# A change to a kernel

A Trainium2 kernel in raw Bass. Each change is traced through the code before it is run; then its result is given, and at the end why.

## The inputs

From the reference program:

~~~python
D_MODEL = 1024
BATCH = 1
SEQ = 512
DEPTH = 1
N_META = 16
BLOCK = 128
LEAD = BLOCK
FOX_HD = 64
FOX_HEADS = D_MODEL // FOX_HD
FOX_W = FOX_HEADS * FOX_HD
RET_HEADS = 4
RET_DK = D_MODEL // (2 * RET_HEADS)
RET_DV = 2 * RET_DK
RET_QK = RET_HEADS * RET_DK
RET_V = RET_HEADS * RET_DV
D_FF = ((8 * D_MODEL // 3 + 127) // 128) * 128
IN_SIZES = (FOX_W, FOX_W, FOX_W, FOX_HEADS, RET_QK, RET_QK, RET_V, RET_V, D_MODEL, D_MODEL)
N_IN = sum(IN_SIZES)
IN_SPLITS = [int(s) for s in np.cumsum(IN_SIZES)[:-1]]
EPS = 1e-6
GN_EPS = 1e-5
ROPE_BASE = 10000.0
FORGET_BIAS_INIT = 3.0
NEG = -1e30
_first_inputs = first_inputs
_narrow_inputs = first_inputs
DEPTH_2 = 2
GRID_W = 64
CTX_LEN = 256
HEAD_DIM = 64
NA_HEADS = 6
NA_WIN_R = 8
NA_WIN_C = 16
SG_GROUPS = 4
SG_CHUNK = 128
GQA_Q_HEADS = 6
GQA_KV_HEADS = 2
Q_BLOCK = 128
ROPE_THETA = 10000.0
D_A = NA_HEADS * HEAD_DIM
D_B = SG_GROUPS * HEAD_DIM
D_C = GQA_Q_HEADS * HEAD_DIM
D_MIX = D_A + D_B + D_C
N_MOD = 6
def setup_inputs(seed=0):
    out = dict(first_inputs(seed))
    for name, value in second_inputs(seed + 1).items():
        if name != "x":
            out[name + "_2"] = value
    return out
def setup_inputs(seed=0):
    import zlib
    import numpy as np
    out = dict(_drawn_inputs(seed))
    spreads = {}
    factors = {'b_mod_2': 4.01,
     'rpb_2': 34.637,
     'b_s_2': 35.327,
     'g_sgu_2': 39.426,
     'g_q_2': 8.0,
     'g_k_2': 8.0,
     'g_out_2': 8.0}
    for name, (base, spread) in spreads.items():
        noise = np.random.default_rng([zlib.crc32(name.encode()), seed]).standard_normal(out[name].shape)
        drawn = base * np.exp(spread * noise) if base else spread * noise
        out[name] = jnp.asarray(drawn.astype(out[name].dtype))
    for name, factor in factors.items():
        out[name] = (out[name] * factor).astype(out[name].dtype)
    return out
~~~

## The kernel

This version passes the check below. Parts that the changes do not touch are left out, as marked.

~~~python
import concourse.bass as bass
from concourse import mybir
import numpy as np
F32 = mybir.dt.float32
F32R = mybir.dt.float32r
BF16 = mybir.dt.bfloat16
U16 = mybir.dt.uint16
ACT = mybir.ActivationFunctionType
ALU = mybir.AluOpType
AX = mybir.AxisListType.X
D = 1024
KT = 8
# ... lines 13 to 15 left out
T1 = NMETA + TX
# ... lines 17 to 22 stand in the diff
VEC = {}
_n = 0
# ... lines 25 to 31 stand in the diff
MODS = [(l, m) for l in range(2) for m in range(24)]
# ... lines 33 to 37 left out
    def did(self, *keys):
        self.n += self.step
        for k in keys:
            self.at[k] = self.n
        return self.sem, self.step
    def here(self, key):
        self.at[key] = self.n
    def of(self, key):
        return self.sem, self.at[key] if self.known else 0
# ... lines 47 to 49 left out
    def then_inc(self, sem, step):
        return self
class Count:
# ... lines 53 to 56 left out
    def activation(self, *a, **k):
        return Counted()
# ... lines 59 to 70 left out
    def reciprocal(self, *a, **k):
        return Counted()
# ... lines 73 to 77 left out
        return Counted()
# ... lines 79 to 84 stand in the diff
        self.nc, self.A, self.out = nc, A, out
        self.order, self.bank_of, self.slot, self.before, self.opened = [], {}, {}, {}, {}
        self.mm = Signal(nc.alloc_semaphore("matmuls"))
# ... lines 88 to 90 left out
        self.dve = Signal(nc.alloc_semaphore("vector_results"))
# ... lines 92 to 98 left out
        self.PS = nc.alloc_psum_tensor("PS", [128, 8, 512], F32)
# ... lines 100 to 105 left out
        if key not in self.loads:
# ... lines 107 to 127 left out
        self.RS, p = at("RS", [128, 3, 528], F32, p)
        self.SM, p = at("SM", [128, 112], F32, p)
# ... lines 130 to 155 left out
        self.AG, p = at("AG", [128, 4, 4, 2], F32, p)
        self.AY, p = at("AY", [128, 2, 4, 4], F32, p)
# ... lines 158 to 231 left out
    def vec(self, name, k=0):
        a = VEC[name][0] + k
        return self.V[:, a:a + 1]
# ... lines 235 to 241 left out
    def psb(self, b, n=512, p=128):
        return self.PS[0:p, b, 0:n]
    def psb2(self, b, a, z, p=128):
        return self.PS[:, :, :].rearrange("p b n -> p (b n)")[0:p, b * 512 + a:b * 512 + z]
    def bank(self, key):
        return self.bank_of[key]
    def fence(self, name):
        return [(s, ("bar", name)) for s in (self.mm, self.act, self.dve, self.pool)]
    def plans(self):
        vec, mod = self.vec, self.mod
# ... lines 252 to 297 left out
    def fox_rs(self, which, m, i):
        n = FOX_CH[which][i][1]
        t = (self.RS, self.RS2)[fox_slot(which, m, i)]
        return t[:, 0, 0:n], t[:, 1, 0:n], self.RS[:, 2, 0:n]
    def qk_out(self, l, s, c):
        dst, nm, m, chs, g, mul = qk_item(l, s)
# ... lines 304 to 306 left out
    def qk_third(self, l, s, c):
        c0, n = self.norms[f"a{l}"].chunks[c]
        dst, nm, m, chs, g, mul = qk_item(l, s)
        t = {"QA": self.QA, "KA": self.KA, "QC": self.QC, "KC": self.KC}[dst]
        return t[:, m, c0 - 16:c0 - 16 + n]
    def zvar(self, l):
        return self.SM[:, 48:60].rearrange("p (i c) -> p i c", c=2)[:, 0:6 - 2 * l, 1]
# ... lines 314 to 316 left out
class Norm:
    def __init__(self, p, id, chunks, scale, bias, dst, off, XC, SQ, PA, ready, needs):
        self.id, self.chunks, self.scale, self.bias, self.dst, self.off = id, chunks, scale, bias, dst, off
        self.XC, self.SQ, self.PA, self.ready, self.needs, self.p = XC, SQ, PA, ready, needs, p
        self.rms = bias is None
        self.eps = 1e-6 / ALPHA ** 2 if id[0] in "bd" else 1e-6
    def n(self, i):
        return self.chunks[i][1]
# ... lines 325 to 342 left out
    def rs(self, i, j):
        a = 264 * (i % 2)
        return self.p.RS[:, j, a:a + self.n(i)]
# ... lines 346 to 365 left out
TWO = [(0, 264), (264, 264)]
LAT = [(16, 512)]
# ... lines 368 to 370 left out
FOX_CH = {"q": LAT, "k": TWO}
# ... lines 372 to 378 left out
QK_ITEMS = [("QC", "qc", 0, "gq", 0.125), ("QA", "qa", 0, None, 0.125), ("KC", "kc", 0, "gk", 1.0),
# ... lines 380 to 398 left out
def fox_before(which, m, i):
    n = FOX_ORDER.index((which, m, i)) - 2
    return FOX_ORDER[n] if n >= 0 else None
def stacked_fox(p, h):
    return [(p.act, ("sk_twice", h)), (p.pool, ("sq_low", h)), (p.pool, ("sk_low", h)), (p.dve, ("sk_low", h))]
def qk_item(l, s):
    dst, nm, m, g, mul = QK_ITEMS[s]
# ... lines 406 to 420 left out
def qk_means(l):
    return [(t, c) for s in range(14) for t, f, c in qk_steps(l, s) if f == "mean"]
# ... lines 423 to 447 left out
    for N in norms:
# ... lines 449 to 561 left out
    def __init__(self, n, h, i, half, blocks, ready, out, add=(), bias=None):
        self.n, self.h, self.i, self.half, self.blocks, self.ready = n, h, i, half, blocks, ready
        self.out, self.add, self.bias, self.hooks = out, add, bias, []
class FoxUnits:
    def __init__(self, p):
        self.p, self.id, self.l, self.Pb, self.PT, self.units = p, "fox", None, p.Pb, p.PT, []
# ... lines 568 to 588 left out
class LatentUnits:
    def __init__(self, p, l):
        self.p, self.id, self.l, self.Pb, self.PT, self.units = p, f"l{l}", l, p.PbA, p.PTA, []
        self.last, self.out_by = {}, {}
        nz = 6 - 2 * l
# ... lines 594 to 639 left out
class Engine:
# ... lines 641 to 655 left out
    def ahead(self):
        order, before = self.p.order, self.p.before
# ... lines 658 to 681 left out
class TensorE(Engine):
    def begin(self, e):
        super().begin(e)
        self.mark, self.bank, self.free, self.divided = self.p.mm, 0, [[] for _ in range(8)], False
        self.empty, self.held, self.closed, self.events = self.p.slot_numbers("base"), {}, set(), {}
        self.parts, self.turn = {}, {}
    def take(self, key, *freed, n=1, part=None):
        if self.divided:
            of = self.parts[part]
            b = of[self.turn[part] % len(of)]
            self.turn[part] += 1
        else:
            if n == 2 and self.bank % 2:
                self.bank += 1
            b = self.bank % 8
            self.bank = (b + n) % 8
        for i in range(b, b + n):
            for s, k in self.free[i]:
                self.e.wait_ge(*s.of(k))
            self.free[i] = []
        self.free[b] = list(freed)
        if n == 2:
            self.free[b + 1] = list(freed)
        self.p.bank_of[key] = b
        return b
# ... lines 707 to 711 left out
        self.divided, self.bank = False, 0
# ... lines 713 to 739 left out
    def lin(self, name, idx, kt, X, off, chunks, key, freed, ready=None, first=0):
# ... lines 741 to 755 left out
    def lin_tok(self, name, g, X, tiles, key, freed, ready=None):
# ... lines 757 to 775 left out
    def tile_item(self, name, idx, kt, X, off, at, key, freed, first, last, ready=None, start=0):
# ... lines 777 to 796 left out
    def step(self, what, *a):
# ... lines 798 to 846 left out
        elif what == "qk":
            l, s, first, last, c = a
            N = p.norms[f"a{l}"]
            dst, nm, m, chs, g, mul = qk_item(l, s)
# ... lines 851 to 884 left out
    def mean(self, N, i):
        p, e = self.p, self.e
        b = self.take(("mean", N.id, i), (p.act, ("mean", N.id, i)))
        for g in (0, 1):
            for k in range(4 * g, 4 * g + 4):
                for s, x in N.ready(i, k):
# ... lines 891 to 900 stand in the diff
    def centre(self, N, i):
        self.total(N, "mu", i, (self.p.dve, ("xs", N.id, i, 1)))
    def square(self, N, i):
# ... lines 904 to 906 left out
        b = self.take(("square", N.id, i), (p.act, ("square", N.id, i)))
        for g in (0, 1):
            e.wait_ge(*p.act.of(("sq", N.id, i, g)))
            x = self.quarter_sums(b, lambda k: N.sq4(i, g)[:, k, :], g, N.n(i))
        x.then_inc(*p.mm.did(("square", N.id, i)))
    def root_sum(self, N, i):
        self.total(N, "var", i, (self.p.dve, ("eps", N.id, i)))
    def ret_turn(self, s):
        p = self.p
        nm, m, chs = ret_item(s)
        for c, (c0, n) in enumerate(chs):
            self.rope(p.PRM, p.rot(s, c), n, ("r", s, c), [(p.act, ("rot", s, c))])
    def rope(self, perm, src, n, key, ready):
        p, e = self.p, self.e
        b = self.take(("rope", *key), (p.dve, ("sin", *key)))
        for s, x in ready:
            e.wait_ge(*s.of(x))
        e.matmul(p.psb(b, n), perm, src, start=True, stop=True).then_inc(*p.mm.did(("rope", *key)))
    def features(self, src, tiles, cols, key, freed, ready=None):
# ... lines 926 to 968 left out
    def ret_out(self, u):
# ... lines 970 to 972 left out
        e.wait_ge(*p.dve.of(("rs", u)))
# ... lines 974 to 1008 left out
    def project(self, which, m, i, k0, k1):
# ... lines 1010 to 1017 left out
        if k0 == 0:
            self.half_bank = self.take(("pr", which, m, i), (p.act, ("pr", which, m, i)))
        for k in range(k0, k1):
            t = self.mm3(p.psb(self.half_bank, n), wh[:, k * 128:k * 128 + 128], wl[:, k * 128:k * 128 + 128],
# ... lines 1022 to 1025 left out
                self.finished(u)
    def root(self, which, m, i):
        p, e = self.p, self.e
        n = FOX_CH[which][i][1]
        b = self.take(("ms", which, m, i), (p.dve, ("ms", which, m, i)))
        e.wait_ge(*p.act.of(("psq", which, m, i)))
        e.matmul(p.psb(b, n), p.BLK, p.SQT[:, fox_slot(which, m, i), 0:n], start=True, stop=True).then_inc(
            *p.mm.did(("ms", which, m, i)))
    def attention(self, A):
# ... lines 1035 to 1104 left out
    def head_mean(self, l, s, c):
        p, e = self.p, self.e
        o = qk_item(l, s)
        c0, n = o[3][c]
        b = self.take(("hm", l, s, c), (p.dve, ("hm", l, s, c)))
        e.wait_ge(*p.act.of(("hsq", l, s, c)))
        e.matmul(p.psb(b, n), p.BLK, p.SQA[:, qk_slot(l, s, c), 0:n], start=True, stop=True).then_inc(
            *p.mm.did(("hm", l, s, c)))
    def projections(self, l):
        p, e = self.p, self.e
        for s in range(3, 14):
            if s < 10:
                dst, nm, m, chs, g, mul = qk_item(l, s)
# ... lines 1118 to 1146 left out
            self.features(p.OT, tiles, (3, 4, 5, 6, 7, 0, 1, 2), ("of", l, ci), lambda f: (p.dve, ("of", l, ci, f)),
                          lambda f: [(p.scaled_by(f)[0], ("scaled", l, tiles[-1], p.scaled_by(f)[1]))])
# ... lines 1149 to 1160 left out
        self.run(p.sequences[3])
# ... lines 1162 to 1168 stand in the diff
        e.wait_ge(*p.w_arrived(i))
        if p.before[i] is not None:
            e.wait_ge(*p.mm.of(("w", p.before[i])))
# ... lines 1172 to 1189 left out
    def step(self, what, *a):
# ... lines 1191 to 1237 left out
        elif what == "qk":
            l, s, first, last, c = a
            dst, nm, m, chs, g, mul = qk_item(l, s)
            self.begin_tile(f"w2_{nm}", (l, m), 1024, first)
            e.wait_ge(*p.mm.of(("qk3", l, s, c)))
            e.activation(p.qk_third(l, s, c), p.psb(p.bank(("qk3", l, s, c)), 256), ACT.Copy,
                         scale=mul if g is None else 1.0).then_inc(
# ... lines 1245 to 1248 left out
    def mod_copy(self, n):
# ... lines 1250 to 1254 left out
        e.activation(p.MT[:, n % 2, :], p.psb(p.bank(("msum", n))), ACT.Copy).then_inc(
            *p.act.did(("msum", n)))
    def evacuate(self, N, kind, key, i):
        p, e = self.p, self.e
        x, before = self.partial_sum(N, kind, i)
        e.wait_ge(*p.mm.of((key, N.id, i)))
        if before:
            e.wait_ge(*p.mm.of(before))
        e.activation(N.PA[:, x, 0:N.n(i)], p.psb(p.bank((key, N.id, i)), N.n(i)), ACT.Copy, scale=32.0).then_inc(
            *p.act.did((key, N.id, i)))
    def squares(self, N, i):
        p, e = self.p, self.e
        for g in (0, 1):
            if N.rms:
# ... lines 1269 to 1271 left out
            else:
# ... lines 1273 to 1282 stand in the diff
        for s, x in N.needs:
            e.wait_ge(*s.of(x))
        for g in (0, 1):
            if N.rms:
                e.wait_ge(*p.dve.of(("xn", N.id, i, 4 * g + 3)))
            else:
                e.wait_ge(*p.dve.of(("xn", N.id, i, g)))
                for k in range(4 * g, 4 * g + 4):
                    e.activation(N.xc(i, k), N.xc(i, k), ACT.Identity, bias=N.bias(k, c),
                                 scale=N.scale(k, c)).then_inc(*p.act.did(("end", N.id, i, k)))
# ... lines 1293 to 1296 left out
    def silu(self, f, j, c):
        p, e = self.p, self.e
# ... lines 1299 to 1304 stand in the diff
        p, e = self.p, self.e
        ci = sum(1 for j0, nj in CH if j0 <= j) - 1
# ... lines 1307 to 1311 left out
    def rotated(self, s, c):
# ... lines 1313 to 1315 left out
        e.activation(p.rot(s, c), p.psb(p.bank(("rot", s, c)), n), ACT.Copy).then_inc(*p.act.did(("rot", s, c)))
    def retention(self):
# ... lines 1318 to 1328 left out
        for u in range(17):
            if u < 16 and u % 2 == 0:
                m = u // 2
                self.lin("w_rg", (m,))
# ... lines 1333 to 1338 stand in the diff
                h, i = divmod(u - 1, 4)
                e.wait_ge(*p.mm.of(("ro", u - 1)))
                e.wait_ge(*p.dve.of(("gstat", h, i)))
# ... lines 1342 to 1349 stand in the diff
        for i in range(1, n, 2):
            e.wait_ge(*p.mm.of((*key, i)))
            e.activation(dst[:, i, base:base + 256], p.psb(p.bank((*key, i)), 256), ACT.Copy).then_inc(
                *p.act.did((*key, i)))
    def fox(self):
# ... lines 1355 to 1358 left out
        for c, (c0, n) in enumerate(TWO):
            e.wait_ge(*p.mm.of(("ff", c)))
            e.activation(z[:, c0:c0 + n], p.psb(p.bank(("ff", c)), n, 16), ACT.Identity,
                         bias=p.vec("bf")[0:16]).then_inc(*p.act.did(("ff", c)))
# ... lines 1363 to 1368 stand in the diff
        self.project("q", 0, 0, 0, 8)
# ... lines 1370 to 1386 left out
        for f in range(8):
            e.wait_ge(*p.mm.of(("ya", f)))
            e.activation(p.YA[:, f, :], p.psb(p.bank(("ya", f))), ACT.Copy).then_inc(*p.act.did(("ya", f)))
# ... lines 1390 to 1397 left out
    def project(self, which, m, i, k0, k1):
# ... lines 1399 to 1410 left out
        e.activation(o, p.psb(p.bank(("pr", which, m, i)), n), ACT.Copy).then_inc(*p.act.did(("pr", which, m, i)))
        e.wait_ge(*p.act.of(("pr", which, m, i)))
        before = fox_before(which, m, i)
        if before:
            e.wait_ge(*p.mm.of(("ms", *before)))
        e.activation(p.SQT[:, fox_slot(which, m, i), 0:n], o, ACT.Square).then_inc(*p.act.did(("psq", which, m, i)))
        if i == len(chs) - 1:
            self.finished(self.half)
# ... lines 1419 to 1426 stand in the diff
        q, k = p.Q[r0:r0 + 64, m % 2, :], p.K[r0:r0 + 64, m % 2, :]
        o = 64 - r0
        e.wait_ge(*p.dve.of(("scale", "q", m, 0)))
        e.wait_ge(*p.dve.of(("scale", "k", m, 1)))
        if h >= 2:
            e.wait_ge(*p.mm.of(("a", "fox", 4 * h - 5)))
        e.activation(p.QS[r0:r0 + 64, s, :], q, ACT.Copy).then_inc(*p.act.did(("sq_high", h)))
# ... lines 1434 to 1439 stand in the diff
# ... lines 1440 to 1444 left out
    def exp(self, A, u):
# ... lines 1446 to 1452 left out
        e.activation(A.Pb[:, u % 3, 0:n], p.psb2(p.bank(("a", A.id, u)), 0, n), ACT.Exp,
                     bias=p.SM[:, u % 4:u % 4 + 1], accum_out=p.SM[:, 4 + u % 4:5 + u % 4]).then_inc(
# ... lines 1455 to 1487 left out
    def mix(self):
        p, e = self.p, self.e
        for br, (wg, wo, Y, S, G) in enumerate((("w_ga", "w_of", p.YAs, p.YA, p.GT),
# ... lines 1491 to 1493 left out
            for m in range(8):
                self.lin(wg, (m,))
                self.lin(wo, (m,))
# ... lines 1497 to 1502 stand in the diff
# ... lines 1503 to 1508 left out
    def projections(self, l):
        p, e = self.p, self.e
        for s in range(3, 14):
            if s < 10:
                dst, nm, m, chs, g, mul = qk_item(l, s)
# ... lines 1514 to 1519 left out
            if s < 10:
                for c, (c0, n) in enumerate(chs):
                    e.wait_ge(*p.mm.of(("qk", l, s, c)))
                    e.activation(p.qk_out(l, s, c), p.psb(p.bank(("qk", l, s, c)), n), ACT.Copy,
                                 scale=mul if g is None else 1.0).then_inc(*p.act.did(("qk", l, s, c)))
            elif s < 12:
                self.values_out(p.VA, ("va", l, s - 10), 6, (s - 10) * 256)
            else:
# ... lines 1528 to 1533 stand in the diff
# ... lines 1534 to 1537 left out
    def head_square(self, l, s, c):
# ... lines 1539 to 1541 left out
        before = qk_before(l, s, c)
        if before:
# ... lines 1544 to 1552 stand in the diff
        nq = 768 - 256 * l
        n = HEADS.index(h)
# ... lines 1555 to 1568 left out
        e.activation(p.KSA[o:o + 64, s, :], k, ACT.Copy).then_inc(*p.act.did(("sk_twice", l, h)))
# ... lines 1570 to 1577 stand in the diff
        A = p.latent_units[l]
# ... lines 1579 to 1582 left out
        e.activation(p.SQ3[:, 0:z - a], p.OT[:, i, a:z], ACT.Square,
                     accum_out=p.SM[:, 32 + 6 * g + i:33 + 6 * g + i]).then_inc(*p.act.did(("gsq", l, i, g)))
# ... lines 1585 to 1591 stand in the diff
        e.wait_ge(*p.dve.of(("grecip", l, 6)))
        e.activation(o, o, ACT.Copy, scale=p.SM[:, 72 + 6 * g + i:73 + 6 * g + i]).then_inc(
# ... lines 1594 to 1601 left out
    def output(self, l):
        p, e = self.p, self.e
        nz = 6 - 2 * l
# ... lines 1605 to 1608 left out
        for ci in (1, 0) if l == 0 else (0,):
            c0, n = QS[l][ci]
            for f in (3, 4, 5, 6, 7, 0, 1, 2):
                e.wait_ge(*p.mm.of(("of", l, ci, f)))
                e.activation(p.O[0][:, f, c0 - 16:c0 - 16 + n], p.psb(p.bank(("of", l, ci, f)), n), ACT.Copy,
                             scale=p.vec(f"gout{l}", f)).then_inc(*p.act.did(("of_high", l, ci, f)))
    def program(self, e):
        self.begin(e)
        p = self.p
        e.dma_start(p.V[:, :], p.A["vec"]).then_inc(*p.const_in.did())
        e.dma_start(p.CF[:, :, :], p.A["cf"]).then_inc(*p.const_in.did())
# ... lines 1620 to 1625 stand in the diff
        self.fox()
# ... lines 1627 to 1633 left out
class VectorE(Engine):
    def begin(self, e):
        super().begin(e)
        self.mark = self.p.dve
# ... lines 1638 to 1711 left out
    def mod_turn(self, n):
# ... lines 1713 to 1715 left out
        for j, (l, m) in enumerate(self.mod_tiles(n)):
            other, x = (ALU.mult, 1.0 / ALPHA) if m // 8 in (2, 5) else (ALU.add, 1.0 if m // 8 in (1, 4) else 0.0)
            e.tensor_scalar(p.MOD[:, l, m, :], p.psb2(b, 2 * j, 2 * j + 2), p.vec(f"bmod{l}", m), x, ALU.add,
                            other).then_inc(*p.dve.did(("mod", l, m)))
# ... lines 1720 to 1727 stand in the diff
        e.wait_ge(*dve.of((*key, 2)))
        e.scalar_tensor_tensor(y, t, 1.5 * mul, y, ALU.add, ALU.mult).then_inc(*dve.did((*key, 3)))
        e.wait_ge(*dve.of((*key, 3)))
    def centre(self, N, i):
# ... lines 1732 to 1734 left out
        for g in (0, 1):
            e.tensor_tensor(N.xc4(i, g), N.h4(i, g), N.wide(p.psb(b, N.n(i)), i), ALU.subtract).then_inc(
                *p.dve.did(("xs", N.id, i, g)))
# ... lines 1738 to 1747 stand in the diff
        if N.rms:
            for k in range(8):
                e.scalar_tensor_tensor(N.xc(i, k), N.h(i, k), N.scale(k, 0), y, ALU.mult, ALU.mult).then_inc(
                    *p.dve.did(("xn", N.id, i, k)))
        else:
            for g in (0, 1):
                e.tensor_tensor(N.xc4(i, g), N.xc4(i, g), N.wide(y, i), ALU.mult).then_inc(
                    *p.dve.did(("xn", N.id, i, g)))
# ... lines 1756 to 1759 left out
    def gated(self, f, j, c):
# ... lines 1761 to 1764 left out
        e.tensor_tensor(x, x, p.psb(p.bank(("fb", f.tag, j, c)), f.chunks[c][1]), ALU.mult).then_inc(
# ... lines 1766 to 1799 left out
    def rope(self, n, col, sin, rt, key, ready):
# ... lines 1801 to 1804 left out
        e.tensor_tensor(rt, p.psb(p.bank(("rope", *key)), n), sin[:, 1, col:col + n], ALU.mult).then_inc(
# ... lines 1806 to 1811 left out
    def values_out(self, dst, key, n, base, meta=False):
        p, e = self.p, self.e
        for i in range(0, n, 2):
            rows = NMETA if meta and i == 0 else 128
            e.wait_ge(*p.mm.of((*key, i)))
            e.tensor_copy(dst[0:rows, i, base:base + 256], p.psb(p.bank((*key, i)), 256, rows)).then_inc(
# ... lines 1818 to 1846 left out
    def ret_scores(self, u):
# ... lines 1848 to 1850 left out
        e.wait_ge(*p.mm.of(("rs", u)))
# ... lines 1852 to 1858 left out
        e.tensor_tensor(p.SS[0:NMETA, u % 2, 4, :], p.psb2(b, 512, 640, NMETA), p.DT[0:NMETA, h, a:a + 128],
                        ALU.mult).then_inc(*p.dve.did(("rs", u)))
    def ret_norm(self, u):
# ... lines 1862 to 1864 left out
        e.bn_stats(p.ST[:, u % 4, 0:6], p.psb(p.bank(("ro", u)), 256)).then_inc(*p.dve.did(("gstat", h, i)))
        e.wait_ge(*p.dve.of(("gstat", h, i)))
        e.bn_aggr(p.AG[:, h, i, :], p.ST[:, u % 4, 0:6]).then_inc(*p.dve.did(("gaggr", h, i)))
        if i < 3:
# ... lines 1869 to 1876 stand in the diff
            e.tensor_scalar(yt, yt, p.AG[:, h, j, 0:1], y[:, j:j + 1], ALU.subtract, ALU.mult).then_inc(
                *p.dve.did(("gn", h, j)))
    def fox(self):
# ... lines 1880 to 1887 left out
        e.wait_ge(*p.act.of("ln"))
        e.wait_ge(*dve.of("f2"))
        e.reciprocal(u_, u_).then_inc(*dve.did("f3"))
# ... lines 1891 to 1931 left out
    def fox_step(self, m, f, *a):
        if f == "project":
# ... lines 1934 to 1941 stand in the diff
            self.stack(2 * m + a[0])
# ... lines 1943 to 1949 left out
    def project(self, which, m, i, k0, k1):
        if i == 0 and k0 == 0:
            self.half = self.get("w_f" + which, (m,), 1024)
        if k1 == 8 and i == len(FOX_CH[which]) - 1:
            self.finished(self.half)
# ... lines 1955 to 1971 stand in the diff
        o = p.fox_raw(which, m, i)
        e.wait_ge(*p.pool.of(("refined", which, m, i)))
        e.scalar_tensor_tensor(o, o, p.vec("f" + which), r, ALU.mult, ALU.mult).then_inc(
            *p.dve.did(("scale", which, m, i)))
# ... lines 1976 to 1983 left out
    def maximum(self, A, u):
# ... lines 1985 to 1990 left out
        if d.bias is not None:
            e.wait_ge(*p.pool.of(("bias", A.id, d.h)))
            e.tensor_tensor(p.psb2(b, 0, 512), p.psb2(b, 0, 512), d.bias, ALU.add).then_inc(
# ... lines 1994 to 1997 left out
        e.tensor_reduce(p.SM[:, u % 4:u % 4 + 1], p.psb2(b, 0, d.n), AX, ALU.max, negate=True).then_inc(
            *p.dve.did(("max", A.id, u)))
    def sums(self, A, u):
# ... lines 2001 to 2004 left out
        e.reciprocal(p.SM[:, 8 + 2 * (u % 4):9 + 2 * (u % 4)], p.SM[:, 4 + u % 4:5 + u % 4]).then_inc(
            *p.dve.did(("rc", A.id, u)))
    def outputs(self, A, u):
# ... lines 2008 to 2011 left out
        e.tensor_scalar(d.out, p.psb2(p.bank(("c", A.id, u)), 64 * d.half, 64 * d.half + 64),
                        p.SM[:, 8 + 2 * (u % 4):9 + 2 * (u % 4)], None, ALU.mult).then_inc(*p.dve.did(("o", A.id, u)))
# ... lines 2014 to 2034 left out
        for br, (wg, wo, Y, S, G) in enumerate((("w_ga", "w_of", p.YAs, p.YA, p.GT),
                                                ("w_gb", "w_or", p.YBs, p.YB, p.GT2))):
# ... lines 2037 to 2050 left out
                e.tensor_tensor(p.M1[:, m, :], p.M1[:, m, :], g, ALU.add).then_inc(*p.dve.did(("both", br, m)))
# ... lines 2052 to 2056 left out
    def projections(self, l):
        p, e = self.p, self.e
        for s in range(3, 14):
            if s < 10:
                dst, nm, m, chs, g, mul = qk_item(l, s)
# ... lines 2062 to 2070 left out
    def tick(self, l, s):
        p = self.p
        for t, f, c in qk_steps(l, s):
            if f == "mean":
                self.head_mean(l, t, c)
            elif f == "scale":
# ... lines 2077 to 2082 left out
                self.rope_add(p.qk_out(l, t, c), p.RTA[:, 0, 0:512], ("x", l, t))
# ... lines 2084 to 2090 stand in the diff
        p, e = self.p, self.e
# ... lines 2092 to 2098 stand in the diff
        p, e = self.p, self.e
# ... lines 2100 to 2117 left out
    def gate_norm(self, l):
        p, e = self.p, self.e
        nz = 6 - 2 * l
        for i in range(nz):
            st = p.SM[:, 32 + 6 * (i % 2):38 + 6 * (i % 2)]
            e.bn_stats(st, p.ZV[:, i, :]).then_inc(*p.dve.did(("zst", l, i)))
            e.wait_ge(*p.dve.of(("zst", l, i)))
# ... lines 2125 to 2132 stand in the diff
        e.tensor_scalar(zv, zv, p.SM[:, 48 + 2 * i:49 + 2 * i], p.SM[:, 60 + i:61 + i], ALU.subtract,
                        ALU.mult).then_inc(*p.dve.did(("zs", l, i)))
    def gating(self, l, i):
# ... lines 2136 to 2138 left out
        for g in range(4):
            e.scalar_tensor_tensor(p.OT[:, i, 384 + g * 64:448 + g * 64], p.psb2(b, g * 64, g * 64 + 64),
                                   p.vec(f"bs{l}", g), p.ZU[:, i, g * 64:g * 64 + 64], ALU.add,
                                   ALU.mult).then_inc(*p.dve.did(("zg", l, i, g)))
    def group_root(self, l, a, z):
        p, e = self.p, self.e
        nz = 6 - 2 * l
        for g in range(a // 6, z // 6):
            x = p.SM[:, 32 + 6 * g:32 + 6 * g + nz]
            e.wait_ge(*p.act.of(("gsq", l, nz - 1, g)))
# ... lines 2149 to 2155 stand in the diff
        self.fence(f"qkv{l}")
# ... lines 2157 to 2159 left out
    def output(self, l):
        p, e = self.p, self.e
        nz = 6 - 2 * l
        self.group_root(l, 0, 6)
        for i in range(nz):
            o = p.OT[:, i, 0:384]
            e.tensor_scalar(o, o, p.SM[:, 72 + i:73 + i], None, ALU.mult).then_inc(*p.dve.did(("scaled", l, i, 0)))
# ... lines 2167 to 2170 left out
                e.scalar_tensor_tensor(p.O[1][:, f, c0 - 16:c0 - 16 + n], p.psb(p.bank(("of", l, ci, f)), n),
                                       p.vec(f"gout{l}", f), p.O[0][:, f, c0 - 16:c0 - 16 + n].bitcast(F32),
                                       ALU.mult, ALU.subtract).then_inc(*p.dve.did(("of", l, ci, f)))
    def program(self, e):
# ... lines 2175 to 2179 left out
        e.tensor_copy(p.SC[:, :, 0:2], p.SM[:, 80:96].rearrange("p (k c) -> p k c", c=2)).then_inc(*p.dve.did("c"))
# ... lines 2181 to 2190 left out
class PoolE(Engine):
    def begin(self, e):
        super().begin(e)
        self.mark = self.p.pool
# ... lines 2195 to 2258 left out
    def fox_step(self, m, f, *a):
        if f == "refine":
            self.refine(a[0], m, a[1])
        elif f == "stack":
            self.stack(2 * m + a[0])
    def refine(self, which, m, i):
        p, e = self.p, self.e
# ... lines 2266 to 2272 stand in the diff
        e.tensor_tensor(y, y, x, ALU.mult).then_inc(*p.pool.did((*k, 1)))
        e.wait_ge(*p.pool.of((*k, 1)))
        e.tensor_scalar(y, y, -0.5 * mul, 1.5 * mul, ALU.mult, ALU.add).then_inc(*p.pool.did((*k, 2)))
        e.wait_ge(*p.pool.of((*k, 2)))
        e.tensor_tensor(r, r, y, ALU.mult).then_inc(*p.pool.did(("refined", which, m, i)))
# ... lines 2278 to 2350 left out
    def bias_add(self, A, h):
# ... lines 2352 to 2356 left out
        e.tensor_tensor(b, b, p.BM[:, :], ALU.add).then_inc(*p.pool.did(("bias", A.id, h)))
# ... lines 2358 to 2363 left out
    def group_scale(self, l, i):
# ... lines 2365 to 2368 left out
        e.tensor_scalar(o, o, p.SM[:, 78 + i:79 + i], None, ALU.mult).then_inc(*p.pool.did(("scaled", l, i, 1)))
# ... lines 2370 to 2473 left out
def _layout(i):
# ... lines 2475 to 2526 left out
    v = np.zeros((128, NVEC), np.float32)
    def put(name, arr):
        s, n = VEC[name]
        v[:, s:s + n] = arr
    pick = np.zeros((128, 2), np.float32)
# ... lines 2532 to 2537 stand in the diff
    put("bgate", cols(i["b_gate"][0]))
    put("retgn", cols(i["ret_gn"][0]))
    put("fq", np.tile(i["fox_q_norm"][0], 2)[:, None])
    put("fk", np.tile(i["fox_k_norm"][0], 2)[:, None])
    put("bf", np.pad(i["b_forget"][0], (0, 112))[:, None])
    put("c", np.stack([cols(i["c_2"][0]), cols(i["c_ctx_2"])], 2).reshape(128, 16))
    for l in range(2):
        put(f"bmod{l}", cols(i["b_mod_2"][l]))
        put(f"gq{l}", np.tile(i["g_q_2"][l], 2)[:, None])
        put(f"gk{l}", np.tile(i["g_k_2"][l], 2)[:, None])
# ... lines 2548 to 2566 left out
~~~

## The check

Each version is built for the chip and then run in the instruction-level simulator with its race detector on. The run must end, and the outputs must be finite and agree with the reference within bounds. A version can fail by a data race, a semaphore race, a deadlock, NaN or inf, wrong values, a read of memory that it has not written, or a refusal by the build. The simulator fills memory that was never written with NaN and refuses most reads of bytes that still belong to an earlier tile. The race detector takes semaphore waits and drains, with what follows from them, as order. Queue order serves between TensorE's matmuls and transposes, except in the row-tile case below; on another engine it does not order a compute instruction's write after an earlier compute instruction's read, whatever the distance. It also counts as data races, when nothing orders them, two engines on one PSUM bank and 32-partition quadrant, reads included; two matmuls from different row tiles of one tiling mode into one bank and quadrant; and two Pool instructions in which different Q7 cores both read or both write the same 16 partitions, the cores being counted from each operand's start partition. A wait on an engine's compute instruction covers its earlier compute instructions. Most reads of SBUF or PSUM bytes last written under another tensor's name are refused, padding included.

## Change 1, to the kernel above

~~~diff
--- before.py
+++ after.py
@@ -17,6 +17,7 @@
 NFF = 22
 CH = [(0, 8), (8, 7), (15, 7)]
 ALPHA = (2 * 2) ** 0.25
+EPS = [1e-6, 1e-6 / ALPHA ** 2, 1e-5, 0.0]
 BASE = 16512
 TOP = 188256
 NW, AHEAD = 4, 1
@@ -25,7 +26,8 @@
 for _name, _w in [("ffn1", 8), ("mix", 8), ("ffn2", 8), ("bgate", 16), ("retgn", 8), ("fq", 1), ("fk", 1),
                   ("bf", 1), ("c", 16), ("bmod0", 48), ("bmod1", 48), ("gq0", 1), ("gk0", 1), ("gq1", 1),
                   ("gk1", 1), ("gout0", 8), ("gout1", 8), ("ln1g0", 8), ("ln1g1", 8), ("ln1b0", 8),
-                  ("ln1b1", 8), ("ln2g0", 8), ("ln2g1", 8), ("ln2b0", 8), ("ln2b1", 8), ("bs0", 4), ("bs1", 4), ("sum", 2)]:
+                  ("ln1b1", 8), ("ln2g0", 8), ("ln2g1", 8), ("ln2b0", 8), ("ln2b1", 8), ("bs0", 4), ("bs1", 4), ("sum", 2),
+                  ("eps", 4)]:
     VEC[_name] = (_n, _w)
     _n += _w
 NVEC = _n
@@ -79,6 +81,8 @@
     def dma_start(self, *a, **k):
         return Counted()
     def wait_ge(self, *a, **k):
+        return None
+    def preload_act_table_set(self, *a):
         return None
 class Shared:
     def __init__(self, nc, A, out):
@@ -891,10 +895,10 @@
                     e.wait_ge(*s.of(x))
             x = self.quarter_sums(b, lambda k: N.h(i, 4 * g + k), g, N.n(i))
         x.then_inc(*p.mm.did(("mean", N.id, i)))
-    def total(self, N, kind, i, freed):
+    def total(self, N, kind, i, *freed):
         p, e = self.p, self.e
         x, before = self.partial_sum(N, kind, i)
-        b = self.take((kind, N.id, i), freed)
+        b = self.take((kind, N.id, i), *freed)
         e.wait_ge(*p.act.of(("mean" if kind == "mu" else "square", N.id, i)))
         e.matmul(p.psb(b, N.n(i)), p.ONES, N.PA[:, x, 0:N.n(i)], start=True, stop=True).then_inc(
             *p.mm.did((kind, N.id, i)))
@@ -1162,7 +1166,7 @@
 class ScalarE(Engine):
     def begin(self, e):
         super().begin(e)
-        self.mark = self.p.act
+        self.mark, self.logs, self.row = self.p.act, False, {}
     def split(self, i):
         p, e = self.p, self.e
         cols = p.order[i][2]
@@ -1273,10 +1277,23 @@
                 e.wait_ge(*p.dve.of(("xs", N.id, i, g)))
             e.activation(N.sq4(i, g), N.h4(i, g) if N.rms else N.xc4(i, g), ACT.Square).then_inc(
                 *p.act.did(("sq", N.id, i, g)))
+    def log_tables(self):
+        if not self.logs:
+            self.e.preload_act_table_set("natural_log_exp_and_others")
+            self.logs = True
+    def guess(self, y, x, eps, key):
+        e, act = self.e, self.p.act
+        self.log_tables()
+        e.activation(y, x, ACT.Ln, bias=self.p.vec("eps", EPS.index(eps))).then_inc(*act.did((*key, "ln")))
+        e.wait_ge(*act.of((*key, "ln")))
+        e.activation(y, y, ACT.Exp, scale=-0.5).then_inc(*act.did(key))
     def root_norm(self, N, i):
         p, e = self.p, self.e
-        e.wait_ge(*p.dve.of(("eps", N.id, i)))
-        e.activation(N.rs(i, 1), N.rs(i, 0), ACT.Sqrt).then_inc(*p.act.did(("sqrt", N.id, i)))
+        e.wait_ge(*p.mm.of(("var", N.id, i)))
+        if i % 2 in self.row:
+            e.wait_ge(*p.dve.of(self.row[i % 2]))
+        self.row[i % 2] = ("xn", N.id, i, 7 if N.rms else 1)
+        self.guess(N.rs(i, 1), p.psb(p.bank(("var", N.id, i)), N.n(i)), N.eps, ("guess", N.id, i))
     def apply(self, N, i):
         p, e = self.p, self.e
         c = N.cond(i)
@@ -1299,6 +1316,7 @@
         e.wait_ge(*p.mm.of(("fa", f.tag, j, c)))
         if j:
             e.wait_ge(*p.pool.of(("hid", f.tag, j - 1, c)))
+        self.logs = False
         e.activation(f.tm(c), p.psb(p.bank(("fa", f.tag, j, c)), f.chunks[c][1]), ACT.Silu).then_inc(
             *p.act.did(("silu", f.tag, j, c)))
     def hidden_high(self, f, j, c):
@@ -1333,6 +1351,7 @@
                 if u == 0:
                     self.fence("rot")
                 e.wait_ge(*p.mm.of(("rg", m, 0)))
+                self.logs = False
                 e.activation(p.SG[:, m, :], p.psb(p.bank(("rg", m, 0))), ACT.Silu).then_inc(
                     *p.act.did(("rg", m)))
             if u >= 1:
@@ -1342,8 +1361,8 @@
                 e.activation(p.YT[:, i, h * 256:h * 256 + 256], p.psb(p.bank(("ro", u - 1)), 256), ACT.Copy).then_inc(
                     *p.act.did(("ro", u - 1)))
                 if i == 3:
-                    e.wait_ge(*p.dve.of(("geps", h)))
-                    e.activation(p.AY[:, 0, h, :], p.AG[:, h, :, 1], ACT.Sqrt).then_inc(*p.act.did(("gsqrt", h)))
+                    e.wait_ge(*p.dve.of(("gaggr", h, i)))
+                    self.guess(p.AY[:, 0, h, :], p.AG[:, h, :, 1], 1e-5, ("gguess", h))
         self.bar("yb")
     def values_out(self, dst, key, n, base, meta=False):
         p, e = self.p, self.e
@@ -1363,6 +1382,7 @@
         e.wait_ge(*p.act.of(("ff", 1)))
         e.activation(az, z, ACT.Abs).then_inc(*p.act.did("abs"))
         e.wait_ge(*p.act.of("abs"))
+        self.log_tables()
         e.activation(az, az, ACT.Exp, scale=-1.0).then_inc(*p.act.did("eabs"))
         e.wait_ge(*p.dve.of("f1"))
         e.activation(r_, u_, ACT.Ln).then_inc(*p.act.did("ln"))
@@ -1419,8 +1439,11 @@
     def root(self, which, m, i):
         p, e = self.p, self.e
         x, r, y = p.fox_rs(which, m, i)
-        e.wait_ge(*p.dve.of(("ms", which, m, i)))
-        e.activation(r, x, ACT.Sqrt).then_inc(*p.act.did(("msqrt", which, m, i)))
+        e.wait_ge(*p.mm.of(("ms", which, m, i)))
+        before = fox_before(which, m, i)
+        if before:
+            e.wait_ge(*p.dve.of(("scale", *before)))
+        self.guess(r, p.psb(p.bank(("ms", which, m, i)), FOX_CH[which][i][1]), 1e-6, ("mguess", which, m, i))
     def stack(self, h):
         p, e = self.p, self.e
         m, r0, s = h // 2, 64 * (h % 2), h % 2
@@ -1434,6 +1457,7 @@
         e.activation(p.KS[r0:r0 + 64, s, :], k, ACT.Copy).then_inc(*p.act.did(("sk_high", h)))
         e.activation(p.KS[o:o + 64, s, :], k, ACT.Copy).then_inc(*p.act.did(("sk_twice", h)))
     def attention(self, A):
+        self.log_tables()
         for u in range(len(A.units) + 3):
             if u < len(A.units):
                 for hook in A.units[u].hooks:
@@ -1497,6 +1521,7 @@
                 e.wait_ge(*p.mm.of(("gate", br, m, 0)))
                 if m >= 2:
                     e.wait_ge(*p.dve.of(("branch" if br == 0 else "both", br, m - 2)))
+                self.logs = False
                 e.activation(G[:, m % 2, :], p.psb(p.bank(("gate", br, m, 0))), ACT.Sigmoid,
                              bias=p.vec("bgate", 8 * br + m)).then_inc(*p.act.did(("gate", br, m)))
                 if br:
@@ -1528,6 +1553,7 @@
                 dst = (p.ZU, p.ZV)[s - 12]
                 for i in range(6 - 2 * l):
                     e.wait_ge(*p.mm.of(("z", l, s - 12, i)))
+                    self.logs = False
                     e.activation(dst[:, i, :], p.psb(p.bank(("z", l, s - 12, i)), 256), ACT.Gelu_apprx_tanh).then_inc(
                         *p.act.did(("z", l, s - 12, i)))
         self.bar(f"qkv{l}")
@@ -1544,9 +1570,10 @@
             e.wait_ge(*p.mm.of(("hm", *before)))
         e.activation(p.SQA[:, qk_slot(l, s, c), 0:n], p.qk_out(l, s, c), ACT.Square).then_inc(
             *p.act.did(("hsq", l, s, c)))
-        e.wait_ge(*p.dve.of(("hm", l, s, c)))
-        x, r, y = (p.RS[:, j, 0:n] for j in range(3))
-        e.activation(r, x, ACT.Sqrt).then_inc(*p.act.did(("hsqrt", l, s, c)))
+        e.wait_ge(*p.mm.of(("hm", l, s, c)))
+        if qk_means(l).index((s, c)) > 0:
+            e.wait_ge(*p.dve.of(("hs", l, *qk_means(l)[qk_means(l).index((s, c)) - 1])))
+        self.guess(p.RS[:, 1, 0:n], p.psb(p.bank(("hm", l, s, c)), n), 1e-6, ("hguess", l, s, c))
     def latent_stack(self, l, h):
         p, e = self.p, self.e
         hh, r0 = h % 6, 64 * (h % 2)
@@ -1570,8 +1597,8 @@
     def gate_root(self, l):
         p, e = self.p, self.e
         nz = 6 - 2 * l
-        e.wait_ge(*p.dve.of(("zeps", l)))
-        e.activation(p.SM[:, 60:60 + nz], p.zvar(l), ACT.Sqrt).then_inc(*p.act.did(("zsqrt", l)))
+        e.wait_ge(*p.dve.of(("zag", l, nz - 1)))
+        self.guess(p.SM[:, 60:60 + nz], p.zvar(l), 1e-6, ("zguess", l))
     def group_squares(self, l, i, g):
         p, e = self.p, self.e
         a, z = GR[g]
@@ -1585,7 +1612,7 @@
     def group_root(self, l, a, z):
         p, e = self.p, self.e
         e.wait_ge(*p.dve.of(("groot", l, a)))
-        e.activation(p.SM[:, 72 + a:72 + z], p.SM[:, 32 + a:32 + z], ACT.Sqrt).then_inc(*p.act.did(("gsqrt", l, a)))
+        self.guess(p.SM[:, 72 + a:72 + z], p.SM[:, 32 + a:32 + z], 0.0, ("ggroup", l, a))
     def group_scale(self, l, i, g):
         p, e = self.p, self.e
         o = p.OT[:, i, GR[g][0]:GR[g][1]]
@@ -1620,6 +1647,7 @@
         e.dma_start(p.CB[:, :, :], p.A["cb"]).then_inc(*p.const_in.did("all"))
         c0 = VEC["c"][0]
         e.wait_ge(*p.const_in.of("all"))
+        self.logs = False
         e.activation(p.SM[:, 80:96], p.V[:, c0:c0 + 16], ACT.Silu).then_inc(*p.act.did("c"))
         self.run(p.sequences[0])
         self.retention()
@@ -1720,8 +1748,6 @@
     def newton(self, x, y, t, ready, mul, key):
         e, dve = self.e, self.p.dve
         e.wait_ge(*ready)
-        e.reciprocal(y, y).then_inc(*dve.did((*key, 0)))
-        e.wait_ge(*dve.of((*key, 0)))
         e.tensor_tensor(t, y, y, ALU.mult).then_inc(*dve.did((*key, 1)))
         e.wait_ge(*dve.of((*key, 1)))
         e.scalar_tensor_tensor(t, t, -0.5 * mul, x, ALU.mult, ALU.mult).then_inc(*dve.did((*key, 2)))
@@ -1738,10 +1764,11 @@
     def root_norm(self, N, i):
         p, e = self.p, self.e
         x, y, t = (N.rs(i, j) for j in range(3))
-        e.wait_ge(*p.mm.of(("var", N.id, i)))
+        e.wait_ge(*p.act.of(("guess", N.id, i, "ln")))
         e.tensor_scalar(x, p.psb(p.bank(("var", N.id, i)), N.n(i)), N.eps, None, ALU.add).then_inc(
             *p.dve.did(("eps", N.id, i)))
-        self.newton(x, y, t, p.act.of(("sqrt", N.id, i)), 1.0, ("rsqrt", N.id, i))
+        e.wait_ge(*p.dve.of(("eps", N.id, i)))
+        self.newton(x, y, t, p.act.of(("guess", N.id, i)), 1.0, ("rsqrt", N.id, i))
     def apply(self, N, i):
         p, e = self.p, self.e
         y = N.rs(i, 1)
@@ -1869,8 +1896,9 @@
             return
         var, y, w = p.AG[:, h, :, 1], p.AY[:, 0, h, :], p.AY[:, 1, h, :]
         e.wait_ge(*p.dve.of(("gaggr", h, i)))
+        e.wait_ge(*p.act.of(("gguess", h)))
         e.tensor_scalar(var, var, 1e-5, None, ALU.add).then_inc(*p.dve.did(("geps", h)))
-        self.newton(var, y, w, p.act.of(("gsqrt", h)), 1.0, ("grsqrt", h))
+        self.newton(var, y, w, p.dve.of(("geps", h)), 1.0, ("grsqrt", h))
         e.wait_ge(*p.act.of(("ro", u)))
         for j in range(4):
             yt = p.YT[:, j, h * 256:h * 256 + 256]
@@ -1934,8 +1962,6 @@
             self.project(a[0], m, *a[1:])
         elif f == "root":
             self.root(a[0], m, a[1])
-        elif f == "refine":
-            self.refine(a[0], m, a[1])
         elif f == "scale":
             self.head_scale(a[0], m, a[1])
         elif f == "stack":
@@ -1955,17 +1981,12 @@
     def root(self, which, m, i):
         p, e = self.p, self.e
         x, r, y = p.fox_rs(which, m, i)
-        e.wait_ge(*p.mm.of(("ms", which, m, i)))
+        e.wait_ge(*p.act.of(("mguess", which, m, i, "ln")))
         before = fox_before(which, m, i)
         if before:
             e.wait_ge(*p.dve.of(("scale", *before)))
         e.tensor_scalar(x, p.psb(p.bank(("ms", which, m, i)), FOX_CH[which][i][1]), 1e-6, None, ALU.add).then_inc(
             *p.dve.did(("ms", which, m, i)))
-    def refine(self, which, m, i):
-        p, e = self.p, self.e
-        x, r, y = p.fox_rs(which, m, i)
-        e.wait_ge(*p.act.of(("msqrt", which, m, i)))
-        e.reciprocal(r, r).then_inc(*p.dve.did(("mrecip", which, m, i)))
     def head_scale(self, which, m, i):
         p, e = self.p, self.e
         x, r, y = p.fox_rs(which, m, i)
@@ -2084,7 +2105,7 @@
     def head_mean(self, l, s, c):
         p, e = self.p, self.e
         n = qk_item(l, s)[3][c][1]
-        e.wait_ge(*p.mm.of(("hm", l, s, c)))
+        e.wait_ge(*p.act.of(("hguess", l, s, c, "ln")))
         e.tensor_scalar(p.RS[:, 0, 0:n], p.psb(p.bank(("hm", l, s, c)), n), 1e-6, None, ALU.add).then_inc(
             *p.dve.did(("hm", l, s, c)))
     def head_rms(self, l, s, c):
@@ -2092,7 +2113,8 @@
         dst, nm, m, chs, g, mul = qk_item(l, s)
         n = chs[c][1]
         x, r, y = (p.RS[:, j, 0:n] for j in range(3))
-        self.newton(x, r, y, p.act.of(("hsqrt", l, s, c)), mul, ("hrsqrt", l, s, c))
+        e.wait_ge(*p.dve.of(("hm", l, s, c)))
+        self.newton(x, r, y, p.act.of(("hguess", l, s, c)), mul, ("hrsqrt", l, s, c))
         o = p.qk_out(l, s, c)
         e.scalar_tensor_tensor(o, o, p.vec(f"{g}{l}"), r, ALU.mult, ALU.mult).then_inc(*p.dve.did(("hs", l, s, c)))
     def latent_stack(self, l, h):
@@ -2125,8 +2147,9 @@
             e.bn_aggr(p.SM[:, 48 + 2 * i:50 + 2 * i], st).then_inc(*p.dve.did(("zag", l, i)))
         var = p.zvar(l)
         e.wait_ge(*p.dve.of(("zag", l, nz - 1)))
+        e.wait_ge(*p.act.of(("zguess", l)))
         e.tensor_scalar(var, var, 1e-6, None, ALU.add).then_inc(*p.dve.did(("zeps", l)))
-        self.newton(var, p.SM[:, 60:60 + nz], p.SM[:, 66:66 + nz], p.act.of(("zsqrt", l)), 1.0, ("zrsqrt", l))
+        self.newton(var, p.SM[:, 60:60 + nz], p.SM[:, 66:66 + nz], p.dve.of(("zeps", l)), 1.0, ("zrsqrt", l))
     def gate_scale(self, l, i):
         p, e = self.p, self.e
         zv = p.ZV[:, i, :]
@@ -2149,7 +2172,7 @@
             e.tensor_scalar(x, x, 1.0 / (GR[g][1] - GR[g][0]), 1e-6, ALU.mult, ALU.add).then_inc(
                 *p.dve.did(("groot", l, a)))
         self.newton(p.SM[:, 32 + a:32 + z], p.SM[:, 72 + a:72 + z], p.SM[:, 50 + a:50 + z],
-                    p.act.of(("gsqrt", l, a)), 1.0, ("gr", l, a))
+                    p.act.of(("ggroup", l, a)), 1.0, ("gr", l, a))
         p.dve.here(("grecip", l, a))
     def latent_attention(self, l):
         p = self.p
@@ -2266,7 +2289,8 @@
         mul = 0.125 if which == "q" else 1.0
         x, r, y = p.fox_rs(which, m, i)
         k = ("refine", which, m, i)
-        e.wait_ge(*p.dve.of(("mrecip", which, m, i)))
+        e.wait_ge(*p.dve.of(("ms", which, m, i)))
+        e.wait_ge(*p.act.of(("mguess", which, m, i)))
         e.wait_ge(*p.pool.so_far())
         e.tensor_tensor(y, r, r, ALU.mult).then_inc(*p.pool.did((*k, 0)))
         e.wait_ge(*p.pool.of((*k, 0)))
@@ -2532,6 +2556,7 @@
     for c in (0, 1):
         pick[c::32, c] = 1.0
     put("sum", pick)
+    put("eps", np.broadcast_to(np.array(EPS, np.float32), (128, 4)))
     put("ffn1", cols(i["norm_ffn1"][0]))
     put("mix", cols(i["norm_mix"][0]))
     put("ffn2", cols(i["norm_ffn2"][0]))
~~~

### Trace

1. Hunks in order.
   - `EPS` list; `VEC["eps"]`, 4 columns; `NVEC` grows by 4.
   - The count stub gains `preload_act_table_set`.
   - `total` takes `*freed`.
   - ScalarE gains `logs` and `row`, plus `log_tables` and `guess` (Ln, own wait, Exp with scale -0.5).
   - ACT `root_norm` reads the var PSUM bank and writes `N.rs(i,1)`. Retention, fox `root`, `head_square`, `gate_root` and `group_root` also use `guess`.
   - `self.logs = False` stands before Silu, Sigmoid and Gelu.
   - `newton` loses its reciprocal. DVE `root_norm`, `ret_norm`, `root`, `head_mean`, `head_rms` and `gate_norm` change waits.
   - DVE `refine` is removed; Pool `refine` waits on `ms` and `mguess`.
   - The host fills `eps`.

2. Constants. The old widths add to 24+16+8+3+16+96+4+16+64+8+2 = 257 columns, so eps holds 257..260 and NVEC is 261. V grows 16 bytes per partition, small growth. `np.broadcast_to(..., (128, 4))` fits `v[:, 257:261]`. ScalarE issues the V load and executes `e.wait_ge(*p.const_in.of("all"))` before anything else, so every eps column is written before its first read. The lookups are `EPS.index(N.eps)`, whose value is the same expression `1e-6 / ALPHA ** 2` or 1e-6, and the literals 1e-5, 1e-6 and 0.0, giving indices 1, 0, 2, 0 and 3. ALPHA stands above EPS. No lookup fails.

3. `total`. The printed callers pass one pair, for example `(self.p.dve, ("eps", N.id, i))`. Packing and unpacking leaves `take` with the same `freed` list. Equivalent.

4. Is the guess the right quantity? Ln(var+eps), then Exp(-0.5·), gives (var+eps)^-0.5, which is what sqrt followed by reciprocal gave. `newton` then does t=y², t=-0.5·t·x, y=(t+1.5)y with x=var+eps. For the group root, x already contains eps and the bias is 0.0. The smallest argument is about 1e-6, so Ln is finite. The Trainium skill's ScalarE page puts exp and ln in one set, `natural_log_exp_and_others`, with copy, identity and abs filler in every set. A residual error of 165 ULP is squared away by one Newton step. Values agree.

5. Norm PSUM bank. Could ACT and DVE read the var bank together? ACT waits `mm ("var",N.id,i)` and reads in Ln; Exp works in SBUF only. DVE now waits `act ("guess",N.id,i,"ln")`, then reads the bank with `did(("eps",...))`. PE reuses the bank after eps, and eps is itself after ln. Bank accesses run PE, ACT, DVE, PE, each behind a semaphore, which is what the PSUM page asks for per bank and quadrant.

6. Norm row `rs(i,1)`. Previously ACT wrote it after DVE eps, which covered the last xn read. What covers it now?
   - Chunk 0: `row` is empty on the first norm, so no wait; it stores `("xn",id,0,·)`.
   - Chunk 1: slot 1, bytes from column 264, disjoint; n is at most 264.
   - Chunk 2 where present: slot 0, waits the last stored xn of slot 0, index 7 (rms) or 1 (otherwise), the last readers of y.
   - Next norm, chunk 0: waits the last stored xn of slot 0.
   DVE: the newton entry waits Exp's `guess` before reading y, step 3 writes y after key 1, and xn follows key 3. x is written by eps and the new `wait_ge(eps)` precedes its read. The old x read lies behind the wait on key 2. The row closes.

7. Can the row wait deadlock? ACT root(i) needs the last stored DVE xn of its slot, which needs that chunk's ACT guess, earlier on ACT. DVE must already place that xn before its own newton(i), since that newton overwrites y. No cycle.

8. RS between users. After fox or qk, the stored row names an old norm. For a non-rms norm, var depends on DVE `xs`, issued after the earlier DVE reads; for the rms norm after fox, h comes from later mixing behind attention. In the other direction, the first `hguess` of a layer has no DVE wait, but ACT's `apply` itself waited `("xn",id,i,g)` for each chunk of norm a. Covered.

9. Head roots. For index k>0 ACT waits `("hs", l, previous)`, the last reader of `RS[:,1]`. DVE must do scale(k-1) before mean(k), since mean(k) overwrites the single `RS[:,0]`, so the wait can be met. DVE `head_mean` waits `hguess...ln` before touching the bank; `head_rms` waits `hm` for x and `hguess` for y. PE frees the bank on `hm`. Ordered both ways.

10. Fox. ACT waits mm `ms` and, for items from index 2, `dve scale(before)`, which reads the same slot's r. DVE waits `mguess...ln` and the same scale before writing x, and that scale waited Pool `refined`, so Pool's old x reads are finished. Pool waits both `ms` (x) and Exp's `mguess` (r). `head_scale` waits `refined`. Items 0 and 1 have no `before`: ACT writes RS row 1 and RS2 row 1 after only mm `ms`. The mix norm's reads are behind ACT's own `apply` waits and the `yb` bar. Where fox's `u_` and `r_` live is in left-out lines, as is what used RS2 earlier; nothing printed puts them on row 1.

11. Removed DVE `refine`. Its dispatch branch goes too, so a "refine" step reaches no printed action on DVE. The old keys `sqrt`, `msqrt`, `hsqrt`, `gsqrt`, `zsqrt` and `mrecip` have no remaining printed use.

12. Retention. ACT at i=3 waits `("gaggr",h,3)`, covering the four, and reads `AG[:,h,:,1]` into `AY[:,0,h,:]`. DVE waits `gguess` before the in-place `var + 1e-5`, then newton waits `geps`. The write after ACT's read is ordered by Exp's semaphore, itself after Ln. DVE waits nothing later than gguess on ACT before that, so there is no circle.

13. Gate and group. ACT reads zvar after `zag(nz-1)`; DVE changes it in place only after `zguess`. ACT's output 60:66 overlaps group scratch 56:68 of the earlier layer, but `zag` is later on DVE than that newton. The group guess waits `groot` and newton waits `ggroup`.

14. Table preloads. Every non-log function printed resets `logs`; attention calls `log_tables` once. The stub exists for the counting pass and increments nothing, so counts agree. The Trainium skill says a missing function gives wrong values, but that a back-end pass puts a load before each activation needing one. The builder's own acceptance of the call is not printed.

15. Weighing. The riskiest new access is ACT's early write of `RS[:,1]`, without the old DVE eps or ms wait. It closes with `e.wait_ge(*p.dve.of(self.row[i % 2]))` in norms and the `scale`/`hs` waits elsewhere. Residual doubt lies in hidden aliases for the first two fox items and in the preload call. No printed line leads to a failure; the forecast is a pass.

Verdict before the run: it passes the check (chance of passing: 77 in 100).

### Result

The version passed the check. It also gave the right result on a Trainium2 chip.

## Why change 1 passed

A near version failed with a data race:

~~~text
PsumBankConflict: PSUM bank conflict (core 0): Activation READ(PS) and the earlier DVE READ(PS) both use PSUM bank 3, partitions 0-31, and nothing orders them: the earlier instruction is DVE instruction #9 and engine Activation is only synchronized with DVE instructions through #2.
Prior Instruction I-36797 : DVE TensorScalarPtr wait:S[matmuls]>=7 out=[dt.float32@r_RS_58_set:[[1584, 128], [1, 264]]] in=[dt.float32@PS_set+1536:[[4096, 128], [1, 264]], 0.000001] op0=AluOpType.add reverse0=False op1=AluOpType.bypass reverse1=False apply_transpose=False is_tensor_scalar_addr=False is_scalar_tensor_tensor=False is_tensor_tensor_scan=False negate_second_output=False  update:S[vector_results]++1
[cut]
~~~

From that version to this one:

~~~diff
--- before.py
+++ after.py
@@ -915,5 +915,5 @@
         x.then_inc(*p.mm.did(("square", N.id, i)))
     def root_sum(self, N, i):
-        self.total(N, "var", i, (self.p.dve, ("eps", N.id, i)), (self.p.act, ("guess", N.id, i, "ln")))
+        self.total(N, "var", i, (self.p.dve, ("eps", N.id, i)))
     def ret_turn(self, s):
         p = self.p
@@ -1032,5 +1032,5 @@
         p, e = self.p, self.e
         n = FOX_CH[which][i][1]
-        b = self.take(("ms", which, m, i), (p.dve, ("ms", which, m, i)), (p.act, ("mguess", which, m, i, "ln")))
+        b = self.take(("ms", which, m, i), (p.dve, ("ms", which, m, i)))
         e.wait_ge(*p.act.of(("psq", which, m, i)))
         e.matmul(p.psb(b, n), p.BLK, p.SQT[:, fox_slot(which, m, i), 0:n], start=True, stop=True).then_inc(
@@ -1111,5 +1111,5 @@
         o = qk_item(l, s)
         c0, n = o[3][c]
-        b = self.take(("hm", l, s, c), (p.dve, ("hm", l, s, c)), (p.act, ("hguess", l, s, c, "ln")))
+        b = self.take(("hm", l, s, c), (p.dve, ("hm", l, s, c)))
         e.wait_ge(*p.act.of(("hsq", l, s, c)))
         e.matmul(p.psb(b, n), p.BLK, p.SQA[:, qk_slot(l, s, c), 0:n], start=True, stop=True).then_inc(
@@ -1765,5 +1765,5 @@
         p, e = self.p, self.e
         x, y, t = (N.rs(i, j) for j in range(3))
-        e.wait_ge(*p.mm.of(("var", N.id, i)))
+        e.wait_ge(*p.act.of(("guess", N.id, i, "ln")))
         e.tensor_scalar(x, p.psb(p.bank(("var", N.id, i)), N.n(i)), N.eps, None, ALU.add).then_inc(
             *p.dve.did(("eps", N.id, i)))
@@ -1982,5 +1982,5 @@
         p, e = self.p, self.e
         x, r, y = p.fox_rs(which, m, i)
-        e.wait_ge(*p.mm.of(("ms", which, m, i)))
+        e.wait_ge(*p.act.of(("mguess", which, m, i, "ln")))
         before = fox_before(which, m, i)
         if before:
@@ -2106,5 +2106,5 @@
         p, e = self.p, self.e
         n = qk_item(l, s)[3][c][1]
-        e.wait_ge(*p.mm.of(("hm", l, s, c)))
+        e.wait_ge(*p.act.of(("hguess", l, s, c, "ln")))
         e.tensor_scalar(p.RS[:, 0, 0:n], p.psb(p.bank(("hm", l, s, c)), n), 1e-6, None, ALU.add).then_inc(
             *p.dve.did(("hm", l, s, c)))
~~~

The place most likely to break is the variance bank, which gains a second reader. ScalarE's Ln in `guess` and VectorE's eps add both read `p.psb(p.bank(("var", N.id, i)), N.n(i))`. The passing code keeps them apart with `e.wait_ge(*p.act.of(("guess", N.id, i, "ln")))` before the VectorE read. TensorE then needs only `("eps", N.id, i)` to reuse the bank, since eps itself follows Ln.

The near version had `e.wait_ge(*p.mm.of(("var", N.id, i)))` there. Its message shows that form: a VectorE TensorScalarPtr with `wait:S[matmuls]>=7`, adding 0.000001 to 264 columns from offset 1536, which is bank 3 (1536/512), into `RS`. The Activation read is ordered with VectorE only through #2, while the add is #9. The Activation instruction is cut; it is likely the Ln of `guess`. Making TensorE wait for both readers freed the bank safely but ordered neither reader against the other. The `ms` and `hm` banks carry the same cure; their failure was not run separately.

The deciding rule is one engine at a time per PSUM bank and 32-partition quadrant, reads included. The check and message state it, and the PSUM skill page reports that it raises an error on trn2. Before the change only VectorE read these banks.

The trace in hindsight. Step 5 decided it, with steps 9 and 10 repeating the argument for `hm` and `ms`. At least two statements are false. Step 4: "The smallest argument is about 1e-6"; with ALPHA squared equal to 2, norms in "bd" use an eps of 5e-7, still finite under Ln. Step 14: "Every non-log function printed resets `logs`"; Copy, Square, Identity and Abs do not, only Silu, Sigmoid and Gelu do. The skill page calls cheap functions filler in every set. Step 10 guessed the slot map and left-out uses of RS2 and fox's `u_` and `r_`; steps 7 and 9 assumed step order from lines partly left out. The pass and chip run settle that the preload call is accepted and that no alias shows.

To carry over. When a change lets a second engine read a PSUM bank, check that one reader waits on the other; having the next TensorE writer wait for both does not order the two reads.
